# A change to a kernel

A Trainium2 kernel in Tile. Each change is traced through the code before it is run; then its result is given, and at the end why.

## The inputs

From the reference program:

~~~python
D_MODEL = 1024
BATCH = 1
SEQ = 1024
DEPTH = 2
GRID_W = 64
N_HEADS = 16
N_KV_HEADS = 4
HEAD_DIM = D_MODEL // N_HEADS
GROUP = N_HEADS // N_KV_HEADS
Q_BLOCK = 128
ROPE_THETA = 10000.0
ATTN_QKV = N_HEADS * HEAD_DIM + 2 * N_KV_HEADS * HEAD_DIM
GLA_HEADS = 4
GLA_DK = D_MODEL // 2 // GLA_HEADS
GLA_DV = D_MODEL // GLA_HEADS
GLA_QK = GLA_HEADS * GLA_DK
GLA_V = GLA_HEADS * GLA_DV
GATE_RANK = 16
GATE_TAU = 16.0
GLA_CHUNK = 64
GLA_IN = 2 * GLA_QK + 2 * GLA_V + 2 * GATE_RANK
D_FF = 4 * D_MODEL
N_MIXERS = 2
N_ATTN = (DEPTH + 1) // 2
N_GLA = DEPTH // 2
EPS = 1e-6
kernel_name = 'hybrid_gqa_axialrope_bigla_sqrelu'
_drawn_inputs = setup_inputs
def setup_inputs(seed: int = 0) -> dict:
    key = jax.random.key(seed)
    ks = jax.random.split(key, 16)
    nrm = lambda k, shape, fan_in: jax.random.normal(k, shape, jnp.float32) * (fan_in ** -0.5)
    gain = lambda k, shape: 1.0 + 0.05 * jax.random.normal(k, shape, jnp.float32)
    return {
        'x': jax.random.normal(ks[0], (BATCH, SEQ, D_MODEL), jnp.float32),
        'norm_mix': gain(ks[1], (DEPTH, D_MODEL)),
        'norm_mlp': gain(ks[2], (DEPTH, D_MODEL)),
        'attn_w_qkv': nrm(ks[3], (N_ATTN, D_MODEL, ATTN_QKV), D_MODEL),
        'attn_q_norm': gain(ks[4], (N_ATTN, HEAD_DIM)),
        'attn_k_norm': gain(ks[5], (N_ATTN, HEAD_DIM)),
        'attn_w_o': nrm(ks[6], (N_ATTN, N_HEADS * HEAD_DIM, D_MODEL), N_HEADS * HEAD_DIM),
        'gla_w_in': nrm(ks[7], (N_GLA, D_MODEL, GLA_IN), D_MODEL),
        'gla_w_gate_up': nrm(ks[8], (N_GLA, 2, GATE_RANK, GLA_QK), GATE_RANK),
        'gla_b_gate': 0.1 * jax.random.normal(ks[9], (N_GLA, 2, GLA_QK), jnp.float32),
        'gla_out_norm': gain(ks[10], (N_GLA, GLA_DV)),
        'gla_w_o': nrm(ks[11], (N_GLA, GLA_V, D_MODEL), GLA_V),
        'mlp_w_in': nrm(ks[12], (DEPTH, D_MODEL, D_FF), D_MODEL),
        'mlp_w_out': nrm(ks[13], (DEPTH, D_FF, D_MODEL), D_FF),
        'final_norm': gain(ks[14], (D_MODEL,)),
    }
def setup_inputs(seed=0):
    import zlib
    import numpy as np
    out = dict(_drawn_inputs(seed))
    spreads = {}
    factors = {'attn_q_norm': 8.0, 'attn_k_norm': 8.0, 'gla_b_gate': 3.001, 'gla_out_norm': 2.938}
    for name, (base, spread) in spreads.items():
        noise = np.random.default_rng([zlib.crc32(name.encode()), seed]).standard_normal(out[name].shape)
        drawn = base * np.exp(spread * noise) if base else spread * noise
        out[name] = __import__('jax').numpy.asarray(drawn.astype(out[name].dtype))
    for name, factor in factors.items():
        out[name] = (out[name] * factor).astype(out[name].dtype)
    return out
~~~

## The kernel

This version passes the check below. Parts that the changes do not touch are left out, as marked.

~~~python
from contextlib import ExitStack
from functools import partial
from types import SimpleNamespace
import concourse.bass as bass
import concourse.tile as tile
from concourse import mybir
from concourse.masks import make_identity
F32 = mybir.dt.float32
F32R = mybir.dt.float32r
AF = mybir.ActivationFunctionType
ALU = mybir.AluOpType
AX = mybir.AxisListType
PSUM = bass.MemoryType.PSUM
DRAM = bass.MemoryType.DRAM
P = 128
D = 1024
S = 1024
KT = D // P
HN = S // 2
HALF = (slice(0, HN), slice(HN, S))
EPS = 1e-6
FF = 4096
NFT = FF // P
NPAIR = NFT // 2
# ... lines 25 to 30 stand in the diff
    def pool_of(stack, name, bufs=1, side=None):
        return stack.enter_context(tc.tile_pool(name=name, bufs=bufs, side=side, reuse_waits="tile"))
# ... lines 33 to 38 stand in the diff
        dram = top.enter_context(tc.tile_pool(name="dram", bufs=1, space=DRAM))
        nc.scalar.preload_act_table_set("natural_log_exp_and_others")
        colt = const.tile([P, NCOL], F32, name="colt")
        nc.sync.dma_start(out=colt, in_=cols)
        gneg = const.tile([P, NCOL], F32, name="gneg")
        nc.vector.tensor_scalar_mul(gneg, colt, -0.5)
        ident = const.tile([P, P], F32, name="ident")
        make_identity(nc, ident)
        ones_f = const.tile([P, P], F32, name="ones_f")
        nc.vector.memset(ones_f, 1.0)
        ones = const.tile([P, P], F32R, name="ones")
        nc.scalar.copy(out=ones, in_=ones_f)
# ... lines 51 to 56 stand in the diff
            nc.scalar.copy(out=hi, in_=src)
            (leng or nc.vector).tensor_tensor(out=lo, in0=src, in1=hi.bitcast(F32), op=ALU.subtract)
        def load_w(src, pool=None, tag="w", n=D):
            raw = env.raw.tile([P, D], F32, tag="raw", name="raw")
            nc.sync.dma_start(out=raw[:, :n], in_=src)
            pl = pool or wpool
            wh = pl.tile([P, D], F32R, tag=tag + "h", name=tag + "h")
            wl = pl.tile([P, D], F32R, tag=tag + "l", name=tag + "l")
            split(wh[:, :n], wl[:, :n], raw[:, :n])
            return wh, wl
# ... lines 67 to 70 left out
        def proj(tag, w, x, half):
            ps = bank(tag)
            for k in range(KT):
                ks = slice(k * P, k * P + P)
                mm3(ps, w[0][:, ks], w[1][:, ks], x[0][k][half], x[1][k][half], k == 0, k == KT - 1)
            return ps
        def halves(n):
            return [[None, None] for _ in range(n)]
        def newton(x, n, out=None):
            w = x.shape[-1]
            r0 = env.tmp.tile([P, HN], F32, tag="rs_r", name="rs_r")[:, :w]
            nc.scalar.activation(out=r0, in_=x, func=AF.Ln, bias=epst, scale=1.0 / n)
            nc.scalar.activation(out=r0, in_=r0, func=AF.Exp, scale=-0.5)
            t = env.tmp.tile([P, HN], F32, tag="rs_t", name="rs_t")[:, :w]
# ... lines 85 to 89 left out
        class SumSquares:
            def __init__(self, eng):
                self.eng, self.acc = eng, None
            def add(self, part, sq=None):
                sq = sq or env.tmp.tile([P, HN], F32, tag="sq", name="sq", bufs=2)[:, : part.shape[-1]]
                nc.scalar.activation(out=sq, in_=part, func=AF.Square)
                if self.acc is not None:
                    self.eng.tensor_tensor(out=sq, in0=self.acc, in1=sq, op=ALU.add)
                self.acc = sq
            def parts(self, ah=None, al=None):
                ah = ah or env.tmp.tile([P, HN], F32R, tag="sqh", name="sqh")
                al = al or env.tmp.tile([P, HN], F32R, tag="sql", name="sql")
                split(ah, al, self.acc)
                self.acc = ah, al
            def total(self, mat, tag="c"):
                if not isinstance(self.acc, tuple):
                    self.parts()
                ps = bank(tag)
                nc.tensor.matmul(ps, mat, self.acc[0], start=True, stop=False)
                nc.tensor.matmul(ps, mat, self.acc[1], start=False, stop=True)
                return ps
            def rms(self, n, out=None):
                return newton(self.total(ones), n, out)
        def gain_split(h, g, xh, xl, k, half, sums=None):
            xh[k][half] = big.tile([P, HN], F32R, tag="hi", name="xh")
            xl[k][half] = big.tile([P, HN], F32R, tag="lo", name="xl")
            gk = colt[:, g + k : g + k + 1]
            nc.scalar.activation(out=xh[k][half], in_=h, func=AF.Copy, scale=gk)
            if sums:
                sums.add(h)
            nc.vector.scalar_tensor_tensor(out=xl[k][half], in0=h, scalar=gk, in1=xh[k][half].bitcast(F32), op0=ALU.mult, op1=ALU.subtract)
        def by_token(r, half, rt):
            ps = bank("c")
            for i in range(4):
                nc.tensor.transpose(ps[:, i * P : i * P + P], r[:, i * P : i * P + P], ident)
            nc.scalar.activation(out=rt[:, half * 4 : half * 4 + 4], in_=ps.rearrange("p (a b) -> p a b", b=P)[:, :, 0], func=AF.Copy, scale=-0.5)
# ... lines 126 to 132 stand in the diff
            xh, xl, xr = halves(KT), halves(KT), halves(KT)
            rx = pool.tile([P, 2, HN], F32, name="rx")
            rx2 = pool.tile([P, 2, HN], F32, name="rx2")
            rt = const.tile([P, NCH], F32, name="rt")
            xstack = at.enter_context(ExitStack())
            xpool = pool_of(xstack, "xpool", 16)
            wk = [load_w(wqk[8])]
            for half in range(2):
                for k in range(KT):
                    xr[k][half] = xpool.tile([P, HN], F32, tag="xr", name="xr")
                    nc.sync.dma_start(out=xr[k][half], in_=xT[k][:, HALF[half]])
                if half == 0:
                    wk.append(load_w(wqk[9]))
# ... lines 146 to 149 left out
            xsums = [SumSquares(nc.vector) for _ in range(2)]
            wq = [load_w(wqk[i]) for i in range(2)]
            def x_squares(half):
                for k in range(KT):
                    xsums[half].add(xr[k][half], xr[k][half])
                xsums[half].parts(*[pool.tile([P, HN], F32R, tag=f"qo{2 * half + i}", name="xsq") for i in range(2)])
            tabs = pool.tile([P, 2, S], F32, name="tabs")
            nc.sync.dma_start(out=tabs, in_=rope[:, : 2 * S].rearrange("p (a b) -> p a b", a=2))
            def x_norm(half):
                xsums[half].rms(D, rx[:, half])
# ... lines 160 to 164 left out
            xstack.close()
# ... lines 166 to 168 left out
            def load_v(i):
                wvv.append(load_w(wv[i]))
            hooks += [lambda: None] * 3 + [partial(load_v, i) for i in range(2)]
            apool = pool_of(right, "apool", side="right")
            va = apool.tile([P, NCH, 2, 3, 64], F32R, name="va")
            vb = apool.tile([P, NCH, 2, 3, 64], F32R, name="vb")
            kp = pool_of(right, "kp", 2, side="right")
            qps = [pool_of(right, "qp", 1, side="right")]
            sp = pool_of(right, "sp", 2, side="right")
            kst, q1, q2, mx = {}, {}, {}, {}
            def load_k(g):
                a = kp.tile([P, S], F32R, tag="k1", name="k1")
                b = kp.tile([65, S], F32R, tag="k2", name="k2")
                rows = slice(g * 32, g * 32 + 32)
# ... lines 183 to 188 left out
            def load_q(h):
# ... lines 190 to 192 left out
                src, rows = q_dram[h // 4], slice((h % 4) * 32, (h % 4) * 32 + 32)
                for i in range(4):
                    nc.sync.dma_start(out=a[i * 32 : i * 32 + 32].bitcast(F32), in_=src[i % 2, rows])
# ... lines 196 to 213 left out
            blk_f = pool.tile([P, HN], F32, tag="t2", name="blk_f")[:, :P]
            nc.sync.dma_start(out=blk_f, in_=rope[:, 2 * S :])
            nc.scalar.copy(out=blk, in_=blk_f)
            def qk_tile(t, w=None):
                w = w or [load_w(wqk[2 * t]), load_w(wqk[2 * t + 1])]
                ga, gb = (C_KA, C_KB) if t == 4 else (C_QA, C_QB)
                for half in range(2):
# ... lines 221 to 224 left out
                    sums = SumSquares(nc.vector)
# ... lines 226 to 238 left out
            def products(half, a, b):
                cc, ss = tabs[:, 0, HALF[half]], tabs[:, 1, HALF[half]]
                out = []
                for i, (u, v, op) in enumerate(((a, b, ALU.subtract), (b, a, ALU.add))):
                    t1 = pool.tile([P, HN], F32, tag=f"t1{i}", name="t1", bufs=2)
                    t2 = pool.tile([P, HN], F32, tag="t2", name="t2")
# ... lines 245 to 249 left out
            def rotate(t, half, sums, ab, out):
                sl = HALF[half]
# ... lines 252 to 279 left out
                    vft = env.tmp.tile([P, HN], F32, tag="sq", name="vf", bufs=2)
# ... lines 281 to 296 left out
            oh, ol = halves(KT), halves(KT)
# ... lines 298 to 300 left out
            def scores(h, half, c):
                g, cs, sl = h // 4, slice(c * P, c * P + P), HALF[half]
                ps = bank("a")
                nc.tensor.matmul(ps, kst[g][0][:, cs], q1[h][:, sl], start=True, stop=False)
                nc.tensor.matmul(ps, kst[g][1][:, cs], q2[h][:, sl], start=False, stop=True)
                p = pp.tile([P, HN], F32, tag="p", name="p", bufs=3)
                phh = pp.tile([P, HN], F32R, tag="ph", name="ph")
# ... lines 308 to 314 left out
                (nc.vector if c % 2 == 0 else nc.gpsimd).tensor_tensor(out=pll, in0=p, in1=phh.bitcast(F32), op=ALU.subtract)
                queue.append((h, half, c, phh, pll))
            def values():
                h, half, c, phh, pll = queue.pop(0)
                g = h // 4
                if c == 0:
                    out_bank[0] = bank("c")
                po = out_bank[0]
                two = slice(g % 2, g % 2 + 2)
# ... lines 324 to 327 left out
                if h % 2 == 0:
                    oh[h // 2][half] = big.tile([P, HN], F32R, tag="hi", name="oh")
                    ol[h // 2][half] = big.tile([P, HN], F32R, tag="lo", name="ol")
                dst_h, dst_l = oh[h // 2][half], ol[h // 2][half]
                r0 = env.tmp.tile([P, HN], F32, tag="rs_r", name="r0")
                tt = env.tmp.tile([P, HN], F32, tag="rs_t", name="tt")
                top_, bot = slice(0, 64), slice(64, P)
# ... lines 335 to 342 left out
                src = r0
                if rows != orow:
                    nc.scalar.copy(out=tt[rows], in_=r0[orow])
                    src = tt
                nc.vector.tensor_tensor(out=dst_l[rows], in0=src[rows], in1=dst_h[rows].bitcast(F32), op=ALU.subtract)
            out_bank = [None]
            unit = 16
            for step in range(256):
                h = step // 16
                scores(h, step // 8 % 2, step % 8)
                while unit < min(256, step + LEAD):
# ... lines 354 to 356 left out
                            load_k(n // 4)
                        load_q(n)
                    max_step(n, i)
                    if i == 15:
                        max_end(n)
# ... lines 362 to 367 stand in the diff
        h_dram = dram.tile([KT, P, S], F32, name="h_dram")
        def mm_into(ps, parts, start):
            for i, (wh, wl, xh, xl) in enumerate(parts):
                nc.tensor.matmul(ps, wh, xh, start=start and i == 0, stop=False, skip_group_check=not start)
# ... lines 372 to 395 stand in the diff
                split(wh, wl, src)
                return wh, wl
        def relu_sq(t, src):
            nc.scalar.activation(out=t, in_=src, func=AF.Relu)
            nc.scalar.activation(out=t, in_=t, func=AF.Square)
        B11, B21, B22, T1, T2, T3, T4 = range(7)
        RIGHT = {"P1": B11, "P2": B21, "P3": B22, "P4": T4, "P5": T1, "P6": T2, "P7": T3}
        def mlp_in(win, x, hx, hid, hid_dram):
            blocks = win.rearrange("(j i a) p (b n) -> j a b p i n", i=2, a=2, b=2)
            ngr = NPAIR // 2
# ... lines 406 to 414 stand in the diff
                pl = hx if g < 2 and nm == "s1" else hid
                return pl.tile([P, HN], F32, tag="hx", name=nm)
            def run(g, p):
                wh, wl = factors.pop((g, p))
                xs = x[RIGHT[p]]
                if p == "P1":
                    alpha[g] = [bank("a") for _ in range(2)]
                if p in ("P2", "P5"):
                    beta[g] = [bank("b") for _ in range(2)]
                for i in range(2):
                    ps = (alpha if p in ("P1", "P6", "P7", "P4") else beta)[g][i]
                    parts = []
                    for k in range(4):
                        ks = slice(i * HN + k * P, i * HN + k * P + P)
                        parts.append((wh[:, ks], wl[:, ks], xs[0][k], xs[1][k]))
                    mm_into(ps, parts, p in ("P1", "P2", "P5"))
                    t = tiles.setdefault((g, i), {})
                    if p in ("P1", "P6", "P5"):
                        nm = {"P1": "s1", "P6": "s2", "P5": "s5"}[p]
                        t[nm] = tile_of(g, nm)
                        nc.scalar.copy(out=t[nm], in_=ps)
                    elif p in ("P2", "P7", "P3"):
                        c = t[{"P2": "s1", "P7": "s5", "P3": "s2"}[p]]
                        nc.vector.tensor_tensor(out=c, in0=ps, in1=c, op=ALU.add)
                        relu_sq(c, c)
                        if p == "P2":
                            store(g, i, B11, c)
                        elif p == "P7":
                            store(g, i, B22, c)
                        else:
                            h11, h22 = t["s1"], t["s5"]
                            t1 = tile_of(g, "t1")
                            nc.vector.tensor_tensor(out=t1, in0=c, in1=h11, op=ALU.subtract)
                            store(g, i, T1, t1)
                            t["t2"] = t2 = tile_of(g, "t2")
                            nc.vector.tensor_tensor(out=t2, in0=h22, in1=t1, op=ALU.subtract)
                            store(g, i, T2, t2)
                            nc.vector.tensor_tensor(out=c, in0=h22, in1=c, op=ALU.subtract)
                            store(g, i, T3, c)
                    else:
                        c = tile_of(g, "h21")
                        relu_sq(c, ps)
                        store(g, i, B21, c)
# ... lines 458 to 471 stand in the diff
                        weights[g, sub] = Weights(partial(lambda j, r, c: blocks[j, c, r], 2 * g + sub), raw2 if sub else env.raw)
            def load(g, p, sub):
                loads[g, p, sub] = t = hst.tile([P, 2, HN], F32, tag="hst", name="hst")
                j = 4 * g + 2 * sub
                nc.sync.dma_start(out=t, in_=hid_dram[RIGHT[p], j : j + 2].rearrange("i p n -> p i n"))
            def prep(g, p, sub):
                t = loads.pop((g, p, sub))
                w = weights[g, sub].factor(p)
                xs = []
                for i in range(2):
                    hi = big.tile([P, HN], F32R, tag="hi", name="hh")
                    lo = big.tile([P, HN], F32R, tag="lo", name="hl")
                    split(hi, lo, t[:, i])
                    xs.append((hi, lo))
                factors[g, p, sub] = w, xs
            def parts(f, m, sl=slice(0, HN)):
                (wh, wl), xs = f
                out = []
                for i in range(2):
                    ms = slice(i * HN + m * P, i * HN + m * P + P)
                    out.append((wh[:, ms], wl[:, ms], xs[i][0][:, sl], xs[i][1][:, sl]))
                return out
            DST = {"P1": (0, 0), "P2": (0, 0), "P6": (0, 1), "P7": (4, 1), "P4": (4, 0), "P5": (4, 1), "P3": (0, 1)}
            LAST = {"P2": 0, "P4": 0, "P5": 1, "P3": 1}
            def run(g, p, sub):
                if p == "P1" and sub == 0:
                    alpha[g] = [bank("a") for _ in range(4)]
                if p in ("P2", "P5") and sub == 0:
                    beta[g] = [bank("b" if m < 2 else "c") for m in range(4)]
                chain = (alpha if p in ("P1", "P6", "P7", "P4") else beta)[g]
                start = p in ("P1", "P2", "P5")
                row, half = DST[p]
# ... lines 504 to 509 stand in the diff
                        return
                    for q in range(2):
# ... lines 512 to 522 stand in the diff
                            done(row + m, half)
            steps = [(g, p, sub) for g in range(ngr) for p in ("P1", "P2", "P6", "P7", "P4", "P5", "P3") for sub in range(2)]
            return steps, begin, load, prep, run
        class Finish:
            quarters = True
            def __init__(self, ht, pool):
# ... lines 529 to 534 stand in the diff
                per = HN // n
                for k0 in range(0, KT, per):
                    y = self.pool.tile([P, HN], F32, tag="y", name="y", bufs=2)
                    for i in range(per):
                        k = k0 + i
                        h = self.ht[k][half][:, sl]
                        if eng is nc.vector:
                            eng.scalar_tensor_tensor(out=y[:, i * n : i * n + n], in0=h, scalar=gneg[:, C_FIN + k : C_FIN + k + 1], in1=ro, op0=ALU.mult, op1=ALU.mult)
                            continue
                        nc.scalar.activation(out=h, in_=h, func=AF.Copy, scale=gneg[:, C_FIN + k : C_FIN + k + 1])
                        eng.tensor_tensor(out=y[:, i * n : i * n + n], in0=h, in1=ro, op=ALU.mult)
                    o = slice(half * HN + sl.start, half * HN + sl.stop)
                    nc.sync.dma_start(out=yT[k0 : k0 + per, :, o].rearrange("a p n -> p a n"), in_=y.rearrange("p (a n) -> p a n", a=per))
            def square(self, m, half, sl):
                sq = self.pool.tile([P, HN // 2], F32, tag="s2", name="sq", bufs=5)
                nc.scalar.activation(out=sq, in_=self.ht[m][half][:, sl], func=AF.Square)
                return sq
            def __call__(self, m, half, sl=None):
# ... lines 553 to 559 stand in the diff
                        s = slice(q * 256, q * 256 + 256)
                        sq = self.square(m, 1, s)
                        if m > 4:
                            nc.gpsimd.tensor_tensor(out=sq, in0=self.seg[q], in1=sq, op=ALU.add)
                        self.seg[q] = sq
                    return
                q = sl.start // 256
                sq = self.square(m, 1, sl)
                if m < 3:
# ... lines 569 to 578 stand in the diff
                self.ht = ht
# ... lines 580 to 596 stand in the diff
                    hp = pool_of(mid, "hp", side="right")
                    scratch = mid.enter_context(ExitStack())
                    env.tmp = pool_of(scratch, "tmpr", side="right")
                    big2 = pool_of(one, "big2", 8)
                    ht = halves(KT)
                    x = [([None] * 4, [None] * 4) for _ in range(7)]
                    r = [None, None]
                    def xsplit(what, k, t, pool):
                        x[what][0][k] = pool.tile([P, HN], F32R, tag="hi", name="xh")
                        x[what][1][k] = pool.tile([P, HN], F32R, tag="lo", name="xl")
                        split(x[what][0][k], x[what][1][k], t)
                    def mid_norm(half, sums):
                        r[half] = sums.rms(D, wpool.tile([P, HN], F32, tag="ro", name="rm", bufs=2))
                    def normed(k, half):
                        t = ht[k][half]
# ... lines 612 to 627 stand in the diff
                            nc.sync.dma_start(out=hm_dram[m][:, HALF[half]], in_=h)
                            for _ in range(2):
# ... lines 630 to 681 stand in the diff
                    for m in range(KT):
                        ht[m][half] = hp.tile([P, HN], F32, name=f"h{m}_{half}")
                done = Finish(ht, pool_of(ph, "fin", side="right")) if last else Next(ht)
                steps, begin, load, prep, run = mlp_out(wout, hid_dram, ht, raw2, hst, done)
                begin(0)
                for st in steps[:2]:
                    load(*st)
                for row, half in ((0, 0), (0, 1), (4, 1), (4, 0)):
                    for m in range(row, row + 4):
                        nc.sync.dma_start(out=ht[m][half], in_=hm_dram[m][:, HALF[half]])
                prep(*steps[0])
                for n, st in enumerate(steps):
                    if n + 2 < len(steps):
                        load(*steps[n + 2])
                    if n + 1 < len(steps):
                        prep(*steps[n + 1])
                    if st[1:] == ("P6", 0):
                        begin(st[0] + 1)
                    run(*st)
# ... lines 701 to 711 stand in the diff
            cm = gc.tile([P, 2 * P], F32, name="cm")
            nc.sync.dma_start(out=cm, in_=cmat)
            mask = cm[:, :P].bitcast(mybir.dt.uint32)
            diag = cm[:, P:]
            zt = gc.tile([98, S], F32R, name="zt")
            rt = gc.tile([P, NCH], F32, name="rt")
            nc.scalar.activation(out=zt[96:98].rearrange("p (a b) -> p a b", b=P), in_=ones_f[96:98, None].to_broadcast([2, NCH, P]), func=AF.Copy)
            def log_sigmoid(ps, out=None):
# ... lines 720 to 725 left out
                nc.vector.scalar_tensor_tensor(out=o, in0=four(ps), scalar=0.0, in1=four(e), op0=ALU.min, op1=ALU.subtract)
                return o
            def in_proj(hd, late=None):
                first = hd == 0
                graw = g2.tile([98, 256], F32, tag="graw", name="graw", bufs=1)
                gt = g2.tile([98, 256], F32R, tag="gt", name="gt", bufs=1)
# ... lines 732 to 734 left out
                nc.vector.tensor_tensor(out=gt[64:98], in0=graw[64:98], in1=gt[64:98].bitcast(F32), op=ALU.subtract)
                kt = g2.tile([P, S], F32, tag="kt", name="kt")
                qt = g2.tile([P, S], F32, tag="qt", name="qt", bufs=1)
                def feat(t, w, half, scale):
                    ps = proj("a" if first else "b", w, x, half)
                    if norms and t is qt:
                        norms.pop(0)()
                    nc.vector.scalar_tensor_tensor(
                        out=t[:, HALF[half]], in0=ps, scalar=-0.5 * scale, in1=rg[half], op0=ALU.mult, op1=ALU.mult)
                wq = load_w(gqk[2 * hd]) if first else None
                wk = load_w(gqk[2 * hd + 1])
# ... lines 746 to 753 left out
                def logits(d, half):
                    ps = bank("c")
                    nc.tensor.matmul(ps, gt[:, d * P : d * P + P], zt[:, HALF[half]], start=True, stop=True)
                    c4 = slice(half * 4, half * 4 + 4)
                    log_sigmoid(ps, lg[:, d, c4, 1:])
                    for c in range(half * 4, half * 4 + 4):
                        nc.vector.tensor_tensor_scan(out=lg[:, d, c, 1:], data0=ones_f, data1=lg[:, d, c, 1:], initial=0.0, op0=ALU.mult, op1=ALU.add)
# ... lines 761 to 764 left out
                    nc.vector.tensor_tensor(out=ex[:, :, c4, 2], in0=lg[:, :, c4, P], in1=lg[:, :, c4, 64], op=ALU.subtract)
# ... lines 766 to 769 left out
                def low_rank(c, z):
                    cs = slice(c * P, c * P + P)
                    pt = bank("c")
# ... lines 773 to 827 left out
            def sweep_back(qt, kt, lg, v):
# ... lines 829 to 845 left out
                def weights(c):
# ... lines 847 to 877 left out
            def gate_out(hd, half, sr, po):
                sl = HALF[half]
                sums = SumSquares(nc.vector)
                for e in range(2):
                    sums.add(po[e])
                r = sums.rms(256)
                for e in range(2):
                    y = env.tmp.tile([P, HN], F32, tag="sq", name="y", bufs=2)
                    nc.vector.scalar_tensor_tensor(out=y, in0=po[e], scalar=gneg[:, C_OUT + e : C_OUT + e + 1], in1=r, op0=ALU.mult, op1=ALU.mult)
                    nc.vector.tensor_tensor(out=y, in0=y, in1=sr[e][:, sl], op=ALU.mult)
                    if hd == 3:
                        k = 2 * hd + e
                        gh[k][half] = big.tile([P, HN], F32R, tag="hi", name="og")
                        gl[k][half] = big.tile([P, HN], F32R, tag="lo", name="og")
                        split(gh[k][half], gl[k][half], y)
                        continue
                    yh = env.tmp.tile([P, HN], F32R, tag="sqh", name="yh")
                    yl = env.tmp.tile([P, HN], F32R, tag="sql", name="yl")
                    split(yh, yl, y)
                    nc.sync.dma_start(out=og_dram[0, 2 * hd + e, :, sl], in_=yh.bitcast(F32))
                    nc.sync.dma_start(out=og_dram[1, 2 * hd + e, :, sl], in_=yl.bitcast(F32))
            def sweep_out(hd, v, sr, qe, am, sb_, kf, ex):
                late, state, sfs = None, [None], {}
                def states(c):
                    st = state[0]
                    if c < NCH - 1:
                        pk = bank("c")
# ... lines 905 to 915 left out
                for half in range(2):
                    po = [bank("a") for _ in range(2)]
                    for ci in range(4):
# ... lines 919 to 923 left out
                        for e in range(2):
                            es = slice(e * P, e * P + P)
# ... lines 926 to 934 left out
            late = None
            gh, gl = halves(KT), halves(KT)
            for hd in range(4):
                qt, kt, lg, v = cur
# ... lines 939 to 944 stand in the diff
                                dst[k][half] = big.tile([P, HN], F32R, tag=tag, name="og")
                                nc.sync.dma_start(out=dst[k][half].bitcast(F32), in_=og_dram[i, k, :, HALF[half]])
                late = sweep_out(hd, v, sr, *core)
# ... lines 948 to 955 stand in the diff
    g = lambda n: np.asarray(inp[n])
    def tiles(w):
        m = w.shape[1] // P
        return f(w.reshape(KT, P, m, P).transpose(2, 1, 0, 3).reshape(m, P, D))
    def moving(w):
        return f(w.reshape(2, 4, P, 256).transpose(0, 2, 1, 3).reshape(2, P, D))
    out = {"xT": f(g("x")[0].T.reshape(KT, P, S))}
# ... lines 963 to 966 left out
    for t in range(4):
        for part in (0, 16):
            cq.append(np.concatenate([(4 * t + j) * 64 + dim + part for j in range(4)]))
    for part in (0, 16):
        cq.append(np.concatenate([1024 + j * 64 + dim + part for j in range(4)]))
    out["wqk"] = tiles(w[:, np.concatenate(cq)])
    out["wv"] = moving(w[:, 1280:])
    out["wo"] = tiles(g("attn_w_o")[0])
    out["win0"] = tiles(g("mlp_w_in")[0])
    out["wout0"] = f(g("mlp_w_out")[0].reshape(NFT, P, D))
# ... lines 977 to 990 left out
    out["gwo"] = tiles(g("gla_w_o")[0])
    out["win1"] = tiles(g("mlp_w_in")[1])
    out["wout1"] = f(g("mlp_w_out")[1].reshape(NFT, P, D))
    cols = np.zeros((P, NCOL), np.float32)
    for c, v in ((C_MIX0, g("norm_mix")[0]), (C_MLP0, g("norm_mlp")[0]), (C_MIX1, g("norm_mix")[1]),
                 (C_MLP1, g("norm_mlp")[1]), (C_FIN, g("final_norm")), (C_OUT, g("gla_out_norm")[0])):
# ... lines 997 to 1005 left out
    blk = np.kron(np.eye(4), np.ones((32, 32)))
# ... lines 1007 to 1011 left out
_OUT = (KT, P, S)
def kernel(**inputs):
# ... lines 1014 to 1020 left out
    for name, a in _layout(inputs).items():
        arrays[f"in_{name}_dram"] = a
        args.append(nc.dram_tensor(f"in_{name}_dram", a.shape, _mybir.dt.from_np(a.dtype), kind="ExternalInput").ap())
    args.append(nc.dram_tensor("out_dram", _OUT, F32, kind="ExternalOutput").ap())
# ... lines 1025 to 1028 left out
~~~

## The check

Each version is built for the chip and then run in the instruction-level simulator with its race detector on. The run must end, and the outputs must be finite and agree with the reference within bounds. A version can fail by a data race, a semaphore race, a deadlock, NaN or inf, wrong values, a read of memory that it has not written, or a refusal by the build. The simulator fills memory that was never written with NaN and refuses most reads of bytes that still belong to an earlier tile. Tile gives a tile its slot at its first write; tiles of one tag take their slots in the order in which the code first writes them, while other ready work may be reordered; a deadlock over slots is found when the kernel is built.

## Change 1, to the kernel above

~~~diff
--- before.py
+++ after.py
@@ -25,6 +25,7 @@
 NCH = S // P
 LEAD = 22
 LAG = 3
+LATER = 150
 C_MIX0, C_MLP0, C_MIX1, C_MLP1, C_FIN, C_QA, C_QB, C_KA, C_KB, C_OUT, NCOL = 0, 8, 16, 24, 32, 40, 41, 42, 43, 44, 46
 def trunk_kernel(tc, xT, wqk, wv, wo, win0, wout0, gqk, gv, gvz, gr, gate, gwo, win1, wout1, cols, rope, cmat, yT):
     nc = tc.nc
@@ -33,6 +34,7 @@
     with ExitStack() as top:
         const = pool_of(top, "const")
         env = SimpleNamespace()
+        wraw = pool_of(top, "wraw", 2)
         wpool = pool_of(top, "wpool", 3)
         big = pool_of(top, "big", 16)
         psum = top.enter_context(tc.tile_pool(name="psum", bufs=1, space=PSUM))
@@ -51,6 +53,12 @@
         epst = const.tile([P, 1], F32, name="epst")
         nc.vector.memset(epst, EPS)
         PS_BUFS = {"a": 4, "b": 2, "c": 2}
+        class Turns:
+            def __init__(self, *pools):
+                self.order, self.n = [p for p, k in pools for _ in range(k)], 0
+            def tile(self, *a, **k):
+                self.n += 1
+                return self.order[(self.n - 1) % len(self.order)].tile(*a, **k)
         def bank(tag):
             return psum.tile([P, HN], F32, tag=tag, name="ps_" + tag, bufs=PS_BUFS[tag])
         def split(hi, lo, src, leng=None):
@@ -126,7 +134,7 @@
         kv_dram = dram.tile([4, P, S], F32, name="kv_dram")
         q_dram = [dram.tile([4, P, S], F32, name=f"q_dram{t}") for t in range(4)]
         with ExitStack() as at:
-            env.raw, env.tmp = pool_of(at, "wraw", 2), pool_of(at, "tmp")
+            env.raw, env.tmp = wraw, pool_of(at, "tmp")
             right = at.enter_context(ExitStack())
             ph0 = at.enter_context(ExitStack())
             pool = pool_of(ph0, "ph0")
@@ -362,6 +370,9 @@
                     unit += 1
                 if len(queue) > LAG:
                     values()
+                if step == 200:
+                    ahead = [load_w(wo[m]) for m in range(3)]
+            begun = [proj("b", ahead[m], (oh, ol), 0) for m in range(2)]
             while queue:
                 values()
             right.close()
@@ -372,24 +383,29 @@
                 nc.tensor.matmul(ps, wh, xl, start=False, stop=False, skip_group_check=not start)
                 nc.tensor.matmul(ps, wl, xh, start=False, stop=i == len(parts) - 1, skip_group_check=not start)
         class Weights:
-            def __init__(self, block, pool):
+            def __init__(self, block, pool, order=("11", "12", "21", "22")):
                 self.block, self.pool = block, pool
                 self.raw = {}
-                for rc in ("11", "12", "21", "22"):
-                    self.load(rc)
-            def load(self, rc):
-                self.raw[rc] = t = self.pool.tile([P, D], F32, tag="raw", name="raw")
-                nc.sync.dma_start(out=t.rearrange("p (i n) -> p i n", i=2), in_=self.block(int(rc[0]) - 1, int(rc[1]) - 1))
-            def factor(self, p):
-                raw = self.raw
-                if p == "P6":
+                self.load(*order)
+            def load(self, *order):
+                for rc in order:
+                    self.raw[rc] = t = self.pool.tile([P, D], F32, tag="raw", name="raw")
+                    nc.sync.dma_start(out=t.rearrange("p (i n) -> p i n", i=2), in_=self.block(int(rc[0]) - 1, int(rc[1]) - 1))
+            def combine(self, reload=True):
+                if "S1" not in self.raw:
+                    raw = self.raw
                     a11, a12, a21, a22 = (raw.pop(k) for k in ("11", "12", "21", "22"))
                     nc.vector.tensor_tensor(out=a22, in0=a21, in1=a22, op=ALU.add)
                     nc.vector.tensor_tensor(out=a21, in0=a11, in1=a21, op=ALU.subtract)
                     nc.vector.tensor_tensor(out=a11, in0=a22, in1=a11, op=ALU.subtract)
                     nc.vector.tensor_tensor(out=a12, in0=a12, in1=a11, op=ALU.subtract)
                     raw.update(S1=a22, S2=a11, S3=a21, S4=a12)
-                    self.load("22")
+                    if reload:
+                        self.load("22")
+            def factor(self, p):
+                raw = self.raw
+                if p not in ("P1", "P2"):
+                    self.combine()
                 src = raw[{"P1": "11", "P2": "12", "P3": "S4", "P4": "22", "P5": "S1", "P6": "S2", "P7": "S3"}[p]]
                 wh = wpool.tile([P, D], F32R, tag="wh", name="wh")
                 wl = wpool.tile([P, D], F32R, tag="wl", name="wl")
@@ -406,9 +422,14 @@
             weights, factors, alpha, beta, tiles = {}, {}, {}, {}, {}
             def begin(g):
                 if g < ngr:
-                    weights[g] = Weights(lambda r, c: blocks[g, r, c], env.raw)
+                    weights[g] = Weights(lambda r, c: blocks[g, r, c], env.raw, ("11", "12") if g == 1 else ("22", "11", "21", "12"))
             def prep(g, p):
                 factors[g, p] = weights[g].factor(p)
+            def combine():
+                weights[0].combine(False)
+                begin(1)
+                weights[0].load("22")
+                weights[1].load("22", "21")
             def store(g, i, what, t):
                 nc.sync.dma_start(out=hid_dram[what, 2 * g + i], in_=t)
             def tile_of(g, nm):
@@ -458,14 +479,15 @@
                         t4 = tile_of(g, "t4")
                         nc.vector.tensor_tensor(out=t4, in0=c, in1=t["t2"], op=ALU.subtract)
                         store(g, i, T4, t4)
-            rest = ("P6", "P5", "P7", "P3", "P4")
+            rest = ("P5", "P6", "P7", "P3", "P4")
             steps = [(g, p) for g in (0, 1) for p in ("P1", "P2")] + [(g, p) for g in (0, 1) for p in rest]
             steps += [(g, p) for g in range(2, ngr) for p in ("P1", "P2") + rest]
-            return steps, begin, prep, run
+            return steps, begin, prep, run, combine
         def mlp_out(wout, hid_dram, ht, raw2, hst, done):
             blocks = wout.rearrange("(j i a) p (b n) -> j a b p i n", i=2, a=2, b=2)
             ngr = NPAIR // 4
             weights, factors, alpha, beta, loads = {}, {}, {}, {}, {}
+            ends = done.ends
             def begin(g):
                 if g < ngr:
                     for sub in range(2):
@@ -504,6 +526,9 @@
                 def drain(m, sl=slice(0, HN)):
                     h = ht[row + m][half][:, sl]
                     nc.vector.tensor_tensor(out=h, in0=chain[m][:, sl], in1=h, op=ALU.add)
+                def close():
+                    while ends:
+                        ends.pop(0)()
                 f = factors[g, p, sub]
                 if g == ngr - 1 and p == "P3" and done.quarters:
                     if sub == 0:
@@ -512,11 +537,15 @@
                         sl = slice(q * 256, q * 256 + 256)
                         for m in range(4):
                             mm_into(chain[m][:, sl], parts(factors[g, p, 0], m, sl) + parts(f, m, sl), False)
+                            if m == 1:
+                                close()
                             drain(m, sl)
                             done(m, half, sl)
+                    close()
                     return
                 for m in range(4):
                     mm_into(chain[m], parts(f, m), start and sub == 0)
+                    close()
                     if sub:
                         drain(m)
                         if g == ngr - 1 and p in LAST:
@@ -529,6 +558,7 @@
                 self.ht, self.pool, self.late = ht, pool, None
                 self.sums = SumSquares(nc.gpsimd)
                 self.seg = {}
+                self.ends = []
             def norm(self, half, sl, ps, eng):
                 n = sl.stop - sl.start
                 ro = newton(ps, D, wpool.tile([P, HN], F32, tag="ro", name="ro", bufs=2)[:, :n])
@@ -553,7 +583,8 @@
                 if half == 0:
                     self.sums.add(self.ht[m][0])
                     if m == KT - 1:
-                        self.norm(0, slice(0, HN), self.sums.total(ones, "a"), nc.gpsimd)
+                        self.sums.parts()
+                        self.ends.append(lambda: self.norm(0, slice(0, HN), self.sums.total(ones, "a"), nc.gpsimd))
                     return
                 if m >= 4:
                     for q in range(2):
@@ -569,10 +600,12 @@
                     nc.vector.tensor_tensor(out=sq, in0=self.seg[q], in1=sq, op=ALU.add)
                     self.seg[q] = sq
                     return
-                ps = bank("a")[:, :256]
-                nc.tensor.matmul(ps, ones_f, self.seg[q], start=True, stop=False)
-                nc.tensor.matmul(ps, ones_f, sq, start=False, stop=True)
-                self.norm(1, sl, ps, nc.vector)
+                def end():
+                    ps = bank("a")[:, :256]
+                    nc.tensor.matmul(ps, ones_f, self.seg[q], start=True, stop=False)
+                    nc.tensor.matmul(ps, ones_f, sq, start=False, stop=True)
+                    self.norm(1, sl, ps, nc.vector)
+                self.ends.append(end)
         class Next:
             quarters = False
             def __init__(self, ht):
@@ -580,17 +613,18 @@
                 self.x = halves(KT), halves(KT)
                 self.sums = [SumSquares(nc.gpsimd) for _ in range(2)]
                 self.ro = [None, None]
+                self.ends = []
             def __call__(self, m, half, sl=None):
                 h = self.ht[m][half]
                 gain_split(h, C_MIX1, *self.x, m, half, self.sums[half])
                 nc.sync.dma_start(out=h_dram[m][:, HALF[half]], in_=h)
             def norm_of(self, half):
                 self.ro[half] = self.sums[half].rms(D, wpool.tile([P, HN], F32, tag="ro", name="ro", bufs=2))
-        def layer_rest(w, src, o, gcol, win, wout, last):
+        def layer_rest(w, src, o, gcol, win, wout, last, ahead, begun):
             hid_dram = dram.tile([7, NPAIR, P, HN], F32, name=f"hid_dram{last}")
             hm_dram = dram.tile([KT, P, S], F32, name=f"hm_dram{last}")
             with ExitStack() as ph:
-                env.raw = pool_of(ph, "mraw", 6)
+                env.raw = Turns((wraw, 2), (pool_of(ph, "mraw", 4), 4))
                 with ExitStack() as one:
                     hx = pool_of(one, "hx", 4, side="right")
                     mid = one.enter_context(ExitStack())
@@ -612,16 +646,22 @@
                         nc.vector.scalar_tensor_tensor(out=t, in0=t, scalar=gneg[:, gcol + k : gcol + k + 1], in1=r[half], op0=ALU.mult, op1=ALU.mult)
                         return t
                     todo = []
+                    hid_pool = []
+                    steps, begin, prep, run, combine = mlp_in(win, x, hx, SimpleNamespace(tile=lambda *a, **k: hid_pool[0].tile(*a, **k)), hid_dram)
+                    weights_ahead = iter(steps)
                     for half in range(2):
                         sums = SumSquares(nc.vector if half else nc.gpsimd)
                         for m in range(KT):
                             if half and m == 2:
                                 mid_norm(0, first)
                                 todo = list(range(KT))
-                            wm = load_w(w[m])
+                            if ahead:
+                                wm = ahead.pop(0)
+                            else:
+                                wm = load_w(w[m])
                             xr = hx.tile([P, HN], F32, tag="hx", name="xr")
                             nc.sync.dma_start(out=xr, in_=src[m][:, HALF[half]])
-                            ps = proj("b" if m % 4 == 0 else "a", wm, o, half)
+                            ps = begun.pop(0) if begun else proj("b" if m % 4 == 0 else "a", wm, o, half)
                             h = ht[m][half] = hp.tile([P, HN], F32, name=f"h{m}_{half}")
                             nc.vector.tensor_tensor(out=h, in0=ps, in1=xr, op=ALU.add)
                             sums.add(h)
@@ -630,52 +670,54 @@
                                 if todo:
                                     k = todo.pop(0)
                                     xsplit(B11 if k < 4 else B21, k % 4, normed(k, 0), big2)
+                            if half and m == 5:
+                                begin(0)
+                            if half and m == 6:
+                                prep(*next(weights_ahead))
+                                prep(*next(weights_ahead))
+                                combine()
                         first = sums
-                    hid_pool = []
-                    steps, begin, prep, run = mlp_in(win, x, hx, SimpleNamespace(tile=lambda *a, **k: hid_pool[0].tile(*a, **k)), hid_dram)
-                    begin(0)
-                    weights_ahead = iter(steps)
-                    prep(*next(weights_ahead))
-                    prep(*next(weights_ahead))
                     mid_norm(1, first)
                     ramp = iter(steps)
-                    begin(1)
                     for _ in range(2):
                         run(*next(ramp))
-                    for k in range(4):
-                        b11, b21, b12, b22 = ht[k][0], ht[4 + k][0], normed(k, 1), normed(4 + k, 1)
-                        nc.vector.tensor_tensor(out=b11, in0=b12, in1=b11, op=ALU.subtract)
-                        t2 = env.tmp.tile([P, HN], F32, tag="sq", name="t2", bufs=2)
-                        nc.vector.tensor_tensor(out=t2, in0=b22, in1=b11, op=ALU.subtract)
-                        xsplit(T2, k, t2, big)
-                        nc.vector.tensor_tensor(out=b21, in0=b21, in1=t2, op=ALU.subtract)
                     for _ in range(2):
                         prep(*next(weights_ahead))
+                    for k in range(4):
+                        normed(k, 1)
+                        nc.vector.tensor_tensor(out=ht[k][0], in0=ht[k][1], in1=ht[k][0], op=ALU.subtract)
+                        xsplit(T1, k, ht[k][0], big)
+                    for _ in range(2):
                         run(*next(ramp))
+                    prep(*next(weights_ahead))
                     for k in range(4):
-                        xsplit(T1, k, ht[k][0], big)
-                    for k in range(4):
-                        nc.vector.tensor_tensor(out=ht[k][1], in0=ht[4 + k][1], in1=ht[k][1], op=ALU.subtract)
-                        xsplit(T3, k, ht[k][1], big)
-                    for k in range(4):
-                        xsplit(B22, k, ht[4 + k][1], big)
-                    scratch.close()
-                    big3 = pool_of(one, "big3", 4)
-                    for k in range(4):
-                        xsplit(T4, k, ht[4 + k][0], big3)
+                        t2 = env.tmp.tile([P, HN], F32, tag="sq", name="t2", bufs=2)
+                        nc.vector.tensor_tensor(out=t2, in0=normed(4 + k, 1), in1=ht[k][0], op=ALU.subtract)
+                        xsplit(T2, k, t2, big)
+                        nc.gpsimd.tensor_tensor(out=ht[4 + k][0], in0=ht[4 + k][0], in1=t2, op=ALU.subtract)
+                    prep(*next(weights_ahead))
+                    with tc.high_priority(offset=-LATER):
+                        for k in range(4):
+                            nc.gpsimd.tensor_tensor(out=ht[k][1], in0=ht[4 + k][1], in1=ht[k][1], op=ALU.subtract)
+                            xsplit(T3, k, ht[k][1], big)
+                        for k in range(4):
+                            xsplit(B22, k, ht[4 + k][1], big)
+                        scratch.close()
+                        big3 = pool_of(one, "big3", 4)
+                        for k in range(4):
+                            xsplit(T4, k, ht[4 + k][0], big3)
                     mid.close()
                     hid_pool.append(pool_of(one, "hid", 16, side="right"))
-                    prep(*next(weights_ahead))
                     for g, p in ramp:
-                        ahead = next(weights_ahead, None)
-                        if ahead:
-                            prep(*ahead)
-                        if p == "P6":
+                        nxt = next(weights_ahead, None)
+                        if nxt:
+                            prep(*nxt)
+                        if p == "P5":
                             begin(g + 1) if g else None
                         run(g, p)
                 env.tmp = pool_of(ph, "tmp2", side="right")
+                raw2 = pool_of(ph, "raw2", 6)
                 hst = pool_of(ph, "hst", 3)
-                raw2 = pool_of(ph, "raw2", 6)
                 hp = pool_of(ph, "hacc", side="right")
                 ht = halves(KT)
                 for half in range(2):
@@ -701,11 +743,11 @@
                 if last:
                     return
                 return done.x, done.ro, [partial(done.norm_of, half) for half in range(2)]
-        x, rg, norms = layer_rest(wo, xT, (oh, ol), C_MLP0, win0, wout0, False)
+        x, rg, norms = layer_rest(wo, xT, (oh, ol), C_MLP0, win0, wout0, False, ahead, begun)
         og_dram = dram.tile([2, KT, P, S], F32, name="og_dram")
         with ExitStack() as ph:
             xh, xl = x
-            env.raw, env.tmp = pool_of(ph, "wraw", 2), pool_of(ph, "tmp")
+            env.raw, env.tmp = wraw, pool_of(ph, "tmp")
             g1 = pool_of(ph, "g1")
             gc = pool_of(ph, "gc")
             g2 = pool_of(ph, "g2", 2)
@@ -939,6 +981,7 @@
                 core = sweep_back(qt, kt, lg, v)
                 sr = silu_r(hd)
                 if hd == 3:
+                    ahead = [load_w(gwo[m]) for m in range(3)]
                     for half in range(2):
                         for k in range(6):
                             for i, dst, tag in ((0, gh, "hi"), (1, gl, "lo")):
@@ -948,8 +991,9 @@
                 if hd + 1 < 4:
                     cur = in_proj(hd + 1, late)
                 else:
+                    begun = [proj("b", ahead[m], (gh, gl), 0) for m in range(2)]
                     late()
-        layer_rest(gwo, h_dram, (gh, gl), C_MLP1, win1, wout1, True)
+        layer_rest(gwo, h_dram, (gh, gl), C_MLP1, win1, wout1, True, ahead, begun)
 def _layout(inp):
     import numpy as np
     f = lambda a: np.ascontiguousarray(np.asarray(a, dtype=np.float32))
~~~

### Trace

1. The diff, in order.
- Header: `LATER = 150`, a priority offset.
- Pools: `wraw` (2 bufs, tag `raw`) moves to `top`, and `Turns` hands `tile()` calls round several pools.
- Attention: `env.raw = wraw`. At `step == 200`, `ahead` takes three `wo` weights (wpool `wh`/`wl`). After the loop, `begun` takes two "b" banks.
- `Weights`: a load order and a separate `combine(reload)`, which works in place on four raw tiles.
- `mlp_in`: new orders in `begin`, a new `combine()`, and P5 moves ahead of P6.
- `mlp_out` and `Finish`/`Next`: the closing norms are deferred through `ends`.
- `layer_rest`: `env.raw = Turns((wraw, 2), (mraw, 4))`. `begin(0)`, two `prep` and `combine()` move inside the projection loop at m = 5 and 6. T1/T2 order changes, some subtracts go to gpsimd, and low priority is set for T3, B22 and T4. `raw2` and `hst` swap.
- GLA: `wraw` is shared, with `ahead` and `begun` for `gwo`.

2. Attention's early projection. Are all `oh[k][0]` written before `begun` reads them? Step 247 is h = 15, half 0, c = 7. With `LAG = 3` the queue keeps three entries, so after step 255 only steps 253 to 255 remain, all of half 1. Half 0 of heads 14 and 15 has been emitted, so the reads name written tiles. The later `values()` calls use bank "c", while `begun` takes the two "b" banks. Unit work stops at 256 (`while unit < min(256, step + LEAD)`), so it is over by step 234. Closed.

3. Use of `begun` in `layer_rest`. `begun.pop(0)` covers m = 0 and 1 of half 0. The m = 4 projection is the third "b" tile and waits for the add of m = 0, which precedes it. `ahead` supplies m = 0, 1, 2, so the two lists agree on weights. Closed.

4. P5 before P6. `alpha` takes P1, P6, P7, P4 in that order still. `beta` starts at P5 and adds P3. P6 writes `s2`; P7 needs `s5`, written at P5; P3 needs `s2` and `s5`. Every name exists by its read, and P5's start falls on new "b" banks after P2's banks are drained. Values agree.

5. `combine` values. S1 = a21+a22 into the "22" tile, S3 = a11-a21 into "21", S2 = S1-a11 into "11", S4 = a12-S2 into "12". This is the old arithmetic. P1 and P2 of group 0 are factored before it overwrites "11" and "12". Values agree. All four tiles stay live until the P5, P6, P7 and P3 factors.

6. Slots of `raw` in the first `layer_rest`. The ring is [wraw, wraw, mraw, mraw, mraw, mraw], indexed by turn mod 6.
- Half 0 loads m = 3..7: turns 0..4. Half 1 loads m = 0..5: turns 5..10.
- `begin(0)` at m = 5 loads ("22","11","21","12"): turn 11 → 5 mraw, 12 → 0 wraw, 13 → 1 wraw, 14 → 2 mraw.
- m = 6 weight: turn 15 → 3 mraw, released after its split.
- `combine()` at m = 6: `begin(1)` loads "11","12": turn 16 → 4 mraw, 17 → 5 mraw. `weights[0].load("22")`: 18 → 0 wraw. `weights[1].load("22", "21")`: 19 → 1 wraw, 20 → 2 mraw.
- m = 7 weight, `wm = load_w(w[m])`: turn 21 → 3 mraw.

7. Can turn 21 get a slot in `mraw`, which has 4? Held there: S1 (turn 11), S4 (turn 14), group 1 "11" (turn 16) and group 1 "12" (turn 17). That is all four once the m = 6 weight has gone. Turn 20 and then turn 21 each need a release, in that order, because they share the pool and tag.
The possible releases are:
- turn 16, after `prep(1, P1)`;
- turn 17, after `prep(1, P2)`;
- S1, after `prep(0, P5)`;
- S4, after `prep(0, P3)`.
Two of these must happen before the m = 7 weight can be loaded.

8. Can those preps run ahead of the m = 7 weight? Each one calls `factor`, which writes `wpool.tile([P, D], F32R, tag="wh", name="wh")`. `load_w` writes `pl.tile(..., tag=tag + "h")` with tag "w" and `pool` None, so it is the same pool and tag "wh". In code order the "wh" tiles are (0,P1), (0,P2), the m = 7 weight, (1,P1), (1,P2), (0,P5) and so on. The remaining preps stand after the loop, behind `mid_norm(1, first)` and two `run` calls. First writes within a tag keep code order, so (1,P1)'s `wh` cannot be written before the m = 7 `wh`. That one is split from the raw tile of turn 21, so it waits for the DMA of turn 21.

9. The circle, then: DMA of turn 21 waits for two `mraw` releases. The releases wait for `prep(1, P1)` and at least one later prep. Those wait for the m = 7 `wh`, and that waits for the DMA of turn 21. Could the slot count be rescued by another assignment? Live before the m = 7 load are four S tiles, "11", "12", the new "22" of group 0, and "22" and "21" of group 1. That is nine tiles against six slots, and none can be released by an instruction written before the m = 7 load. `wraw` is no way out, as S2 and S3 fill it and turns 18 and 19 already queue for it. Not closed.

10. Could omitted lines change the count? The loop body is printed across the diff and kernel. Its only users of `env.raw` are `load_w` and the group-0/1 loads. `normed`, `xsplit` and `mid_norm` take other pools. The old code called `begin(0)` and `begin(1)` after the whole loop, so no projection weight stood behind them. Extra priority would not help, because the ordering is over slots.

11. Remaining places, briefly.
- `ends`: `Next` has an empty list, so `close()` does nothing. In `Finish`, `end` captures local `q`, `sq` and `sl` of its own call, so none of these three is bound late.
- The gpsimd subtracts have SBUF operands only, which the Trainium skill's PSUM page allows (GpSimd cannot touch PSUM).
- GLA `begun` reads `gh[k][0]`: k < 6 come from the reloads, and k = 6, 7 from `gate_out` of head 3. The deciding lines of `sweep_out` are left out; it looks to defer only the last half.
- T1 now reads `ht[k][0]` after the subtract, and T2 reads it again; the order is kept.

12. Weighing. Arithmetic, banks and names hold. The slot circle of steps 6 to 9 does not depend on timing and would be met while slots are given out at build, in the first call of `layer_rest`. The forecast is a deadlock over the `raw` and `wh` slots around the m = 7 weight of half 1.

Verdict before the run: it deadlocks (chance of passing: 7 in 100).

### Result

The version deadlocked.

~~~text
DeadlockException: Deadlock detected!
Tile raw_6794 (needed by I-6795, InstDMACopy from kernel.py::393) is waiting for a slot of tag 'raw' (without tag= or offset=, a tile's tag is its name) of pool 'wraw' (bufs=2); all of that tag's slots are held by raw_6733, raw_6735.
Tile raw_6798 (needed by I-6799, InstDMACopy from kernel.py::393) is waiting for a slot of tag 'raw' (without tag= or offset=, a tile's tag is its name) of pool 'mraw' (bufs=4); all of that tag's slots are held by raw_6731, raw_6737, raw_6790, raw_6792.
If the tiles on a line above must be live at the same time, raise bufs= for their tag or give some of them another tag.
  line 1069, in kernel: with _tile.TileContext(nc) as tc:
~~~

## Trying a fix

Steps 6 to 9 found this: raw_6794 is turn 18, behind raw_6733 and raw_6735 (turns 12, 13); raw_6798 is turn 20, behind raw_6731, raw_6737, raw_6790 and raw_6792 (turns 11, 14, 16, 17). The m = 7 weight must precede `combine()`, with free pools in turn.

~~~diff
--- before.py
+++ after.py
@@ -625,5 +625,5 @@
             hm_dram = dram.tile([KT, P, S], F32, name=f"hm_dram{last}")
             with ExitStack() as ph:
-                env.raw = Turns((wraw, 2), (pool_of(ph, "mraw", 4), 4))
+                env.raw = Turns((pool_of(ph, "mraw", 4), 4), (wraw, 2))
                 with ExitStack() as one:
                     hx = pool_of(one, "hx", 4, side="right")
@@ -676,4 +676,5 @@
                                 prep(*next(weights_ahead))
                                 prep(*next(weights_ahead))
+                            if half and m == 7:
                                 combine()
                         first = sums
~~~

The m = 7 weight becomes turn 16 and is freed by its split. Moving `combine()` alone would send group 1's "12" to `wraw`, filled by S2 and S3, which are freed only later. With `mraw` first, turns 17 and 18 take `wraw` and `mraw`, one slot free in each; turns 19 to 21 follow P6, P7 and P3, and turn 22 follows P5. Later groups use five of six consecutive turns. A second fault hidden in the other moves remains the main risk. Chance of passing: 77 in 100.

The patched version passed the check.

The run confirms that the two hunks together clear the slot circle and expose no second fault. Neither was run alone, so the count against moving `combine()` by itself stays a count, and the patched version was not run on a chip. The patch cures the fault. It gives up writing `combine()` and its loads ahead of the m = 7 projection, and `wraw` as first in the ring. No other printed place needs mending.

## Why change 1 failed

The check states the rule: tiles of one tag are first written in code order. A tile whose first write cannot run yet, for want of a slot or of its data, therefore holds back every later tile of its tag in the same pool. Here turn 20, which waits for a slot, holds back turn 21 in `mraw`, and the m = 7 `wh`, which waits for its data, holds back the `wh` tiles of the later preps. Before the change, `begin(0)` and `begin(1)` stood after the projection loop. Each `raw` tile that waited then depended only on weight factors whose `wh` tiles had no projection weight behind that wait in front of them.

On a chip. The build stops while the instructions are being ordered, so no program exists and nothing reaches a chip.

The trace in hindsight. The forecast was right, by the real cause. Steps 6, 8 and 9 decided it, and nine tiles against six slots holds. Step 7 has the four holders right but lists two releases too early: `combine()` for group 1 works in place on turns 16 and 17, so `prep(1, P1)` and `prep(1, P2)` free neither; those slots come back only after group 1's P6 and P3. That makes the circle tighter. The GLA remark in step 11 ("looks to defer only the last half") rests on left-out lines. The failing run settles the slot circle, not the values in steps 4 and 5 nor that remark; the patched version keeps those lines and passed the check.

To carry over. When weight loads are hoisted into a loop that still loads through the same slots, list the tiles held at each later load, and check that no release which that load needs must itself come after the load, whether through data or through the order of first writes within a tag (here `wh`).
